# Rework of the weight-sum preparation for the down projection's first chunk, with matching changes to the up projection's factor sources, PSUM bank homes and issue order

A Trainium2 kernel in Tile, reviewed for correctness before it was run.

## The reference

~~~python
import math
import jax, jax.numpy as jnp
from jax import lax
import numpy as np
D_MODEL = 2048
BATCH = 1
SEQ = 512
DEPTH = 1
CHUNK = 64
LEFT_CHUNKS = 8
BAND = LEFT_CHUNKS + 1
MIX_WIDTH = D_MODEL
ATTN_WIDTH = MIX_WIDTH // 2
POOL_WIDTH = MIX_WIDTH - ATTN_WIDTH
HEAD_DIM = 128
N_HEADS = ATTN_WIDTH // HEAD_DIM
REL_CLIP = 128
POOL_WINDOWS = (2, 4, 8, 16)
N_POOL_GROUPS = len(POOL_WINDOWS)
POOL_GROUP = POOL_WIDTH // N_POOL_GROUPS
IN_WIDTH = 3 * ATTN_WIDTH + POOL_WIDTH
D_FF = 5632
CONV_WIDTH = 3
NORM_EPS = 1e-6
kernel_name = "hybrid_chunked_attn_multiscale_pool_convffn"
def rms_norm(x, g):
    xf = x.astype(jnp.float32)
    y = xf * lax.rsqrt(jnp.mean(xf * xf, axis=-1, keepdims=True) + NORM_EPS)
    return (y * g.astype(jnp.float32)).astype(x.dtype)
def _band_bias_index():
    q_pos = np.arange(CHUNK) + LEFT_CHUNKS * CHUNK
    k_pos = np.arange(BAND * CHUNK)
    rel = np.clip(q_pos[:, None] - k_pos[None, :], -REL_CLIP, REL_CLIP)
    return (rel + REL_CLIP).astype(np.int32)
def chunked_attention(q, k, v, rel_bias):
    B, S, H, Dh = q.shape
    N = S // CHUNK
    qc = q.reshape(B, N, CHUNK, H, Dh)
    pad = ((0, 0), (LEFT_CHUNKS * CHUNK, 0), (0, 0), (0, 0))
    kc = jnp.pad(k, pad).reshape(B, N + LEFT_CHUNKS, CHUNK, H, Dh)
    vc = jnp.pad(v, pad).reshape(B, N + LEFT_CHUNKS, CHUNK, H, Dh)
    scale = 1.0 / math.sqrt(Dh)
    scores = jnp.concatenate(
        [jnp.einsum('bnqhd,bnkhd->bnhqk', qc, kc[:, j:j + N],
                    preferred_element_type=jnp.float32) for j in range(BAND)],
        axis=-1) * scale
    bias = rel_bias.astype(jnp.float32)[:, _band_bias_index()]
    scores = scores + bias[None, None]
    key_chunk = np.repeat(np.arange(BAND), CHUNK)
    valid = (jnp.arange(N)[:, None] + key_chunk[None, :]) >= LEFT_CHUNKS
    scores = jnp.where(valid[None, :, None, None, :], scores, jnp.float32(-1e30))
    probs = jax.nn.softmax(scores, axis=-1).astype(v.dtype)
    out = 0.0
    for j in range(BAND):
        out = out + jnp.einsum('bnhqk,bnkhd->bnqhd',
                               probs[..., j * CHUNK:(j + 1) * CHUNK], vc[:, j:j + N])
    return out.reshape(B, S, H, Dh)
def multiscale_pool(u, pool_w, pool_scale):
    B, S, _ = u.shape
    uf = u.astype(jnp.float32)
    cs = jnp.cumsum(uf, axis=1)
    pos_count = jnp.arange(1, S + 1, dtype=jnp.float32)
    groups = []
    for g, w in enumerate(POOL_WINDOWS):
        sl = slice(g * POOL_GROUP, (g + 1) * POOL_GROUP)
        csg = cs[..., sl]
        shifted = jnp.pad(csg, ((0, 0), (w, 0), (0, 0)))[:, :S]
        count = jnp.minimum(pos_count, jnp.float32(w))[None, :, None]
        groups.append((csg - shifted) / count - uf[..., sl])
    pooled = jnp.stack(groups, axis=2).astype(u.dtype)
    mixed = jnp.einsum('bsgc,gcd->bsgd', pooled, pool_w).reshape(B, S, POOL_WIDTH)
    return mixed * pool_scale
def causal_dwconv(u, conv_w, conv_b):
    S = u.shape[1]
    up = jnp.pad(u, ((0, 0), (CONV_WIDTH - 1, 0), (0, 0)))
    out = conv_b
    for t in range(CONV_WIDTH):
        out = out + up[:, t:t + S] * conv_w[t]
    return out
def setup_inputs(seed: int = 0) -> dict:
    key = jax.random.key(seed)
    ks = jax.random.split(key, 16)
    f32 = jnp.float32
    nrm = lambda k, shape, s: jax.random.normal(k, shape, f32) * s
    gain = lambda k, n: 1.0 + 0.02 * jax.random.normal(k, (DEPTH, n), f32)
    return {
        "x": nrm(ks[0], (BATCH, SEQ, D_MODEL), 1.0),
        "pre_mix_g": gain(ks[1], D_MODEL),
        "w_in": nrm(ks[2], (DEPTH, D_MODEL, IN_WIDTH), D_MODEL ** -0.5),
        "rel_bias": nrm(ks[3], (DEPTH, N_HEADS, 2 * REL_CLIP + 1), 0.1),
        "pool_w": nrm(ks[4], (DEPTH, N_POOL_GROUPS, POOL_GROUP, POOL_GROUP), POOL_GROUP ** -0.5),
        "pool_scale": gain(ks[5], POOL_WIDTH),
        "w_o": nrm(ks[6], (DEPTH, MIX_WIDTH, D_MODEL), MIX_WIDTH ** -0.5),
        "post_mix_g": gain(ks[7], D_MODEL),
        "pre_ffn_g": gain(ks[8], D_MODEL),
        "w_up": nrm(ks[9], (DEPTH, D_MODEL, 2 * D_FF), D_MODEL ** -0.5),
        "conv_w": nrm(ks[10], (DEPTH, CONV_WIDTH, 2 * D_FF), CONV_WIDTH ** -0.5),
        "conv_b": nrm(ks[11], (DEPTH, 2 * D_FF), 0.01),
        "w_down": nrm(ks[12], (DEPTH, D_FF, D_MODEL), D_FF ** -0.5),
        "post_ffn_g": gain(ks[13], D_MODEL),
    }
def reference(x, pre_mix_g, w_in, rel_bias, pool_w, pool_scale, w_o, post_mix_g,
              pre_ffn_g, w_up, conv_w, conv_b, w_down, post_ffn_g):
    B, S, _ = x.shape
    for l in range(DEPTH):
        h = rms_norm(x, pre_mix_g[l])
        z = h @ w_in[l]
        q = z[..., :ATTN_WIDTH].reshape(B, S, N_HEADS, HEAD_DIM)
        k = z[..., ATTN_WIDTH:2 * ATTN_WIDTH].reshape(B, S, N_HEADS, HEAD_DIM)
        v = z[..., 2 * ATTN_WIDTH:3 * ATTN_WIDTH].reshape(B, S, N_HEADS, HEAD_DIM)
        u = z[..., 3 * ATTN_WIDTH:]
        a = chunked_attention(q, k, v, rel_bias[l]).reshape(B, S, ATTN_WIDTH)
        p = multiscale_pool(u, pool_w[l], pool_scale[l])
        m = jnp.concatenate([a, p], axis=-1) @ w_o[l]
        x = x + rms_norm(m, post_mix_g[l])
        h = rms_norm(x, pre_ffn_g[l])
        up = causal_dwconv(h @ w_up[l], conv_w[l], conv_b[l])
        y = (jax.nn.gelu(up[..., :D_FF], approximate=True) * up[..., D_FF:]) @ w_down[l]
        x = x + rms_norm(y, post_ffn_g[l])
    return x
_drawn_inputs = setup_inputs
def setup_inputs(seed=0):
    import zlib
    import numpy as np
    out = dict(_drawn_inputs(seed))
    spreads = {}
    factors = {'pre_mix_g': 3.249,
     'rel_bias': 5.425,
     'pool_scale': 3.342,
     'post_mix_g': 3.428,
     'pre_ffn_g': 3.434,
     'conv_b': 6.831,
     'post_ffn_g': 4.813}
    for name, (base, spread) in spreads.items():
        noise = np.random.default_rng([zlib.crc32(name.encode()), seed]).standard_normal(out[name].shape)
        drawn = base * np.exp(spread * noise) if base else spread * noise
        out[name] = __import__('jax').numpy.asarray(drawn.astype(out[name].dtype))
    for name, factor in factors.items():
        out[name] = (out[name] * factor).astype(out[name].dtype)
    return out
~~~

## The kernel before

This version passed the check below.

Parts that the change does not touch are left out, as marked.

~~~python
import math
from contextlib import ExitStack
import concourse.bass as bass
import concourse.tile as tile
from concourse import mybir
from concourse._compat import with_exitstack
from concourse.masks import make_identity
F32 = mybir.dt.float32
F32R = mybir.dt.float32r
AF = mybir.ActivationFunctionType
ALU = mybir.AluOpType
AX = mybir.AxisListType
P = 128
S = 512
D = 2048
NT = S // P
KD = D // P
CHUNK = 64
HEADS = 8
DH = 128
ATTN = HEADS * DH
WINDOWS = (2, 4, 8, 16)
F = 5632
KF = F // P
EPS = 1e-6
WARM = 9
NU = KF // 2
EARLY = 5
PAIRED = EARLY - 1
CU = 4
AHEAD = 3
T = S // 2
SCALE = 1.0 / math.sqrt(DH)
PAD = 16
V_PREMIX = 0
V_POSTMIX = V_PREMIX + KD
V_PREFFN = V_POSTMIX + KD
V_PSCALE = V_PREFFN + KD
V_CONV = V_PSCALE + 8
V_ALL = V_CONV + 4 * 2 * KF
# ... lines 41 to 44 left out
class Weights:
    def __init__(self, specs, load, ahead):
        self.specs, self.load, self.ahead, self.tiles, self.used = specs, load, ahead, [], 0
    def prefetch(self, n=None):
        upto = min(len(self.specs), self.used + (self.ahead if n is None else n))
        while len(self.tiles) < upto:
            self.tiles.append(self.load(*self.specs[len(self.tiles)]))
    def get(self, name, ahead=None):
        assert self.specs[self.used][0] == name, (self.specs[self.used][0], name)
        self.used += 1
# ... lines 55 to 59 left out
def encoder_layer(ctx: ExitStack, tc: tile.TileContext, x, xT, vecs, rel, post_mix, post_ffn,
# ... lines 61 to 63 left out
    const = ctx.enter_context(tc.tile_pool(name="const", bufs=1))
    phase = ctx.enter_context(ExitStack())
    big = phase.enter_context(tc.tile_pool(name="big", bufs=1))
    mixing = ctx.enter_context(ExitStack())
    acc = mixing.enter_context(tc.tile_pool(name="acc", bufs=1))
    psum = ctx.enter_context(tc.tile_pool(name="psum", bufs=1, space=bass.MemoryType.PSUM))
    singles = ctx.enter_context(ExitStack())
    def upper(name, stack):
        return stack.enter_context(tc.tile_pool(name=name, bufs=1, space=bass.MemoryType.PSUM, reuse_waits="tile"))
    upper_pool = upper("psb", singles)
    dram = ctx.enter_context(tc.tile_pool(name="dram", bufs=1, space=bass.MemoryType.DRAM))
    cycle = list(range(8))
    def bank(name, at=None):
# ... lines 77 to 80 left out
        return pool.tile([P, 512], F32, tag=f"ps{at}", bufs=1, name=name)
    def acc8(name, which, dt=F32):
        return acc.tile([P, 2048], dt, tag="acc" + which, bufs=2, name=name)
    def raw4(name):
        return big.tile([P, 1024], F32, tag="raw", bufs=6, name=name)
    def w4(name):
        return big.tile([P, 1024], F32R, tag="w4", bufs=8, name=name)
    vec = const.tile([P, V_ALL], F32, name="vec")
    nc.sync.dma_start(vec[:, :V_CONV], vecs[:, :V_CONV])
    ident = const.tile([P, P], F32, name="ident")
    make_identity(nc, ident)
    ones = const.tile([P, 1], F32, name="ones")
    nc.vector.memset(ones, 1.0)
    early = const.tile([P, P], F32, name="early")
    nc.vector.memset(early, 0.0)
    table = const.tile([P, 1], F32, name="table")
    nc.scalar.activation(table, ones, AF.Copy)
    mhalf = const.tile([P, NT], F32, name="mhalf")
# ... lines 99 to 102 left out
    def col(v, i):
        return vec[:, v + i:v + i + 1]
    def split(hi, lo, src, scale=None):
        if scale is None:
            rounded = nc.scalar.activation(hi, src, AF.Copy)
# ... lines 108 to 112 left out
        return rounded.ins
    def load_w(name, src, a, b, ring=w4):
        n = a * b
        raw, hi, lo = raw4(name + "r"), ring(name + "h"), ring(name + "l")
        load_w.last = nc.sync.dma_start(raw[:, :n].rearrange("p (a b) -> p a b", a=a), src).ins
        split(hi[:, :n], lo[:, :n], raw[:, :n])
        return tuple(v[:, :n].rearrange("p (a b) -> p a b", a=a) for v in (hi, lo))
    def mm3(ps, l, r, first, last):
        nc.tensor.matmul(ps, l[0], r[0], start=first, stop=False)
        nc.tensor.matmul(ps, l[0], r[1], start=False, stop=False)
        nc.tensor.matmul(ps, l[1], r[0], start=False, stop=last)
    def whole(name):
        return big.tile([P, 8 * S], F32R, tag="hT", bufs=4, name=name)
    def hT4(name, shape):
        return whole(name).rearrange("p (s a b) -> p s a b", s=2, a=shape)
    def factor8(v, a):
        return v.rearrange("p (a s b) -> p s a b", s=2, a=a)
    def blk(hT, kb, sl=slice(None)):
        return tuple(hT[kb // 4][:, part, kb % 4, sl] for part in range(2))
    def part(w, *idx):
# ... lines 133 to 166 left out
    wo_sum = {i: dram.tile([ATTN, ATTN], F32, name=f"wo_sum{i}") for i in (5, 7, 6, 3)}
    wo_factor = {1: wo_quarter(0, 0), 2: wo_quarter(0, 1), 4: wo_quarter(1, 1), **wo_sum}
    WO_ORDER = 1, 2, 6, 7, 4, 5, 3
# ... lines 170 to 173 left out
    def wo_sums():
        def piece(src, r):
            return src[r * 256:(r + 1) * 256, :]
        steps = [(5, wo_quarter(1, 1), 0), (7, wo_quarter(0, 0), 0), (5, wo_quarter(1, 0), 1), (7, wo_quarter(1, 0), 1),
# ... lines 178 to 189 left out
    R = const.tile([P, S], F32, name="R")
    rt = const.tile([P, NT], F32, name="rt")
    const.tile([P, 40], F32, name="place")
# ... lines 193 to 221 left out
    with tc.tile_pool(name="p1", bufs=2, reuse_waits="tile") as p1:
        def t512(tag, dt=F32, bufs=2):
            return p1.tile([P, S], dt, tag=tag, bufs=bufs, name=tag)
# ... lines 225 to 234 left out
        recip = p1.tile([P, len(WINDOWS), PAD], F32, name="recip", bufs=1)
# ... lines 236 to 239 left out
        pth = p1.tile([P, 1408], F32R, tag="pth", bufs=1, name="pth")
        ptl = p1.tile([P, 1408], F32R, tag="ptl", bufs=1, name="ptl")
        PT_AT, PT_Q = (0, 512, 896, 1152), (0, P, 2 * P, 2 * P)
# ... lines 243 to 287 left out
        def scores(h):
# ... lines 289 to 295 left out
            for t in range(NT):
# ... lines 297 to 301 left out
                nm = p1.tile([P, 1], F32, tag="st", bufs=16, name="nm")
                nc.vector.tensor_reduce(nm, s[:, :n], axis=AX.X, op=ALU.max, negate=True)
                sm = p1.tile([P, 1], F32, tag="st", bufs=16, name="sm")
                nc.scalar.activation(s[:, :n], s[:, :n], AF.Exp, bias=nm, accum_out=sm)
                rs = p1.tile([P, 1], F32, tag="st", bufs=16, name="rs")
# ... lines 307 to 331 left out
        def pool_keep(g, j, ps):
            w = WINDOWS[g]
            u = p1.tile([P, PAD + S], F32, tag="u", bufs=2, name="u")
# ... lines 335 to 337 left out
            while step < w:
                nxt = p1.tile([P, PAD + S], F32, tag="us", bufs=2, name="us")
# ... lines 340 to 343 left out
            edge = p1.tile([P, PAD], F32, tag="uf", bufs=2, name="uf")
# ... lines 345 to 411 left out
        GROUPS = (0, 4), (4, 2), (6, 2)
# ... lines 413 to 430 left out
        def mf(i, k0, n, v):
            put(wo_f[i], k0, n, v)
        def at(f, kb, sl=slice(None)):
            return tuple(f[kb // 4][:, half, kb % 4, sl] for half in range(2))
        def second(k0, n):
# ... lines 436 to 472 left out
        X = new_banks("mx", 0)
# ... lines 474 to 481 left out
    NC = (NU - 2) // CU
    H, C = S // 2, D // 2
    gd = [[dram.tile([P, CU, 2, H], F32, name=f"gd{c}_{i}") for i in range(2)] for c in range(NC)]
    gd_last = [dram.tile([P, 2, S], F32, name=f"gd{u}") for u in (NU - 2, NU - 1)]
    sums = {n: dram.tile([2 * P, C], F32, name=f"sum{n}") for n in ("11", "16", "53", "74", "57")}
    ctx.enter_context(tc.tile_pool(name="edge", bufs=1, side="right")).tile([P, 56], F32, name="edge")
    pr = ctx.enter_context(tc.tile_pool(name="pr", bufs=2, side="right", reuse_waits="tile"))
    ps_ = phase.enter_context(tc.tile_pool(name="side", bufs=1, side="right", reuse_waits="tile"))
    later, turns = {}, {}
    def side(name):
        return ps_.tile([P, S], F32, tag="side", bufs=1, name=name)
    def right_tile(tag, name, dt=F32R):
        n = turns[tag] = turns.get(tag, -1) + 1
        if later and n % (2 + LATER[tag]) >= 2:
            return later[tag](name, dt)
        return pr.tile([P, CU, S], dt, tag=tag, bufs=2, name=name)
    LATER = {"raw1": 1, "wh": 2, "wl": 1}
    def raw1(name, dt=F32):
        return right_tile("raw1", name, dt)
    def in_turn(dest, src):
        with tc.issue_after(in_turn.last):
            in_turn.last = nc.sync.dma_start(dest, src).ins
        return in_turn.last
    in_turn.last = load_w.last
    def w_block(j, l, c=0, cs=slice(0, C)):
        r = 256 * CU * c
        return w_down[r:r + 256 * CU, l * C + cs.start:l * C + cs.stop].rearrange(
            "(u j p) n -> p u j n", j=2, p=P)[:, :, j, :]
    wd_sum = {i: dram.tile([P, CU, C], F32, name=f"wd_sum{i}") for i in (5, 7, 6, 4)}
    def wd_sums():
        for n, src, add in ((5, w_block(0, 0), 0), (7, w_block(0, 1), 0), (5, w_block(0, 1), 1), (7, w_block(1, 1), 1),
                            (6, wd_sum[5], 0), (6, w_block(1, 1), 1), (4, wd_sum[6], 0), (4, w_block(1, 0), 1)):
            for u in range(CU):
                if add:
                    with tc.issue_after(factors.last_add):
                        nc.gpsimd.dma_start(wd_sum[n][:, u, :], src[:, u, :], accum_op=ALU.add)
                else:
                    with tc.issue_after(factors.last_load):
                        nc.sync.dma_start(wd_sum[n][:, u, :], src[:, u, :])
                yield
    def right(c, cc):
        cs = slice(cc * S, (cc + 1) * S)
        def load(j, l, ring=None):
            b = (ring or (later["raw2"] if j else raw1))(f"b{j}{l}")
            (nc.sync.dma_start if c > 1 else in_turn)(b, w_block(j, l, c, cs))
            return b
        def first_chunk(i):
            if i in (1, 2):
                return ahead.pop((cc, i), None) or load(i - 1, 0, raw1)
            b = (raw1 if i in (7, 3) else later["raw2"])(f"b{i}")
            in_turn(b, w_block(1, 1, c, cs) if i == 3 else wd_sum[i][:, :, cs])
            return b
        b = {}
        order = yield
        while True:
            i = order
            if i < 0 and c:
                b[11] = load(0, 0)
            elif i < 0:
                ahead[cc, -i] = first_chunk(-i)
            if i < 0:
                order = yield
                continue
            if c == 0:
                v = first_chunk(i)
            else:
                for jl in {1: (11, 12), 5: (11, 12), 7: (22,), 6: (22,), 3: (22,), 2: (21,), 4: (21,)}[i]:
                    if jl not in b:
                        b[jl] = load(jl // 10 - 1, jl % 10 - 1)
                for n, into, other in ((5, 11, 12), (7, 12, 22), (6, 11, 22), (4, 21, 11)):
                    if i == n:
                        nc.vector.tensor_add(b[into], b[into], b[other])
                v = b[{1: 11, 5: 11, 7: 12, 6: 11, 2: 21, 3: 22, 4: 21}[i]]
            if not later and len(firsts) < 2:
                pair = whole("b").rearrange("p (s u n) -> p s u n", s=2, u=CU)
                hi, lo = pair[:, 0], pair[:, 1]
            else:
                hi, lo = right_tile("wh", "bh"), right_tile("wl", "bl")
            split(hi, lo, v)
            order = yield hi, lo
    ORDER, LAST_ORDER = (1, 5, 7, 6, 2, 3, 4), (1, 2, 5, 7, 6, 3, 4)
# ... lines 563 to 565 left out
    DEST = {1: "16", 5: "57", 7: "57", 6: "16", 2: "11", 3: "53", 4: "74"}
    ADDED = {2: 1, 3: 5, 4: 7}
    kept, begun, ahead = {}, set(), {}
    def multiply(l, r):
        ps = [bank(f"p{t}") for t in range(2)]
        for u in range(CU):
            for t in range(2):
                mm3(ps[t], part(l, u, slice(t * P, (t + 1) * P)), part(r, u), u == 0, u == CU - 1)
        return ps
    def keep_product(c, cc, i, ps):
        if i in ADDED:
            v = u = kept.pop((cc, ADDED[i]))
            if i == 2 and (not c or order_of(c, cc) is LAST_ORDER):
                v = later["part"]("part")
# ... lines 580 to 593 left out
    x2d = [dram.tile([P, D], F32, name=f"x2d{t}") for t in range(2, NT)]
    def hold(tag, name, dt=F32R):
        return pr.tile([P, CU, S], dt, tag=tag, bufs=2, name=name)
# ... lines 597 to 600 left out
    class Factors:
        AHEAD, LOOK = 4, 6
        def __init__(self):
            n = 2 * NU
            self.order = [(k, i) for k in range(EARLY) for i in (1, 2)]
            self.order += [(0, 5), (0, 7), (1, 5), (0, 6), (1, 7), (1, 6), (0, 3), (1, 3), (0, 4), (1, 4)]
            self.order += [(j, i) for i in (4, 7, 5, 6, 3) for j in (2, 3)]
            for k in range(EARLY - 1, n):
                late = [(k - 1, 6), (k - 1, 3)]
                if k < EARLY:
                    o = [(k, 4), (k, 5), (k + 1, 4), (k, 7)]
                elif k == n - 1:
                    o = [(k, 4), (k, 1), (k, 5), (k, 2), *late, (k, 6), (k, 7)]
                else:
                    o = [(k, 4), (k, 1), (k, 2), *late, (k, 5), (k, 7)][k == EARLY:]
                self.order += o
            self.order += [(n - 1, 3)]
            self.last = n - 1
            self.alone = *range(EARLY), n - 1
            self.raw, self.made, self.loaded, self.used = {}, [], 0, 0
            self.held = {"x": [], "r": []}
            self.homes = []
        def block(self, k, m, kh):
            return w_up[k // 2, k % 2, m, kh]
        def source(self, k, i):
            if i == 1:
                return "y"
            if i == 2:
                return "z"
            if i == 7:
                return "v" if k < EARLY else "y"
            if i in (6, 3) and k in (2, 3):
                return "v"
            return "w" if i == 4 and k in self.alone else "x"
        LOADS = {"x": (1, 1), "w": (1, 1), "y": (0, 0), "z": (0, 1), "v": (1, 0), "u": (0, 1)}
        def ahead(self, k, v):
            self.raw[k, "x"] = v
            nc.sync.dma_start(v, self.block(k, 1, 1))
            self.add(k, "x", 1, 0)
        def load(self, k, i):
            what = "u" if i == 3 and k in (1, 2, 3, 4) else self.source(k, i)
            if (k, what) in self.raw:
                return True
            in_x = what == "x" and k >= 2 or what == "w" and k == self.last
            held, n = (self.held["x"], 3) if in_x else (self.held["r"], 6)
            if len(held) >= n and held[-n] in self.raw:
                return False
            if in_x and p3 is None:
                return False
            held.append((k, what))
            v = raw_x("wx") if in_x else raw4("w" + what)
            self.last_load = in_turn(v, self.block(k, *self.LOADS[what]))
            self.raw[k, what] = v
            if what == "x" and k in self.alone:
                self.add(k, "x", 1, 0)
            if what == "v":
                self.add(k, "v", 0, 0)
            return True
        def add(self, k, what, m, kh):
            self.last_add = nc.gpsimd.dma_start(self.raw[k, what], self.block(k, m, kh), accum_op=ALU.add).ins
        def make(self, k, i):
            early, what = k < EARLY, self.source(k, i)
            v = self.raw[k, what]
            if i == 6 and k in (2, 3):
                nc.vector.tensor_add(v, v, self.raw.pop((k, "w")))
            if i == 3 and k:
                nc.vector.tensor_add(v, v, self.raw.pop((k, "u" if early else "z")))
            hi, lo = self.homes.pop(0) if self.homes else (w4("wfh"), w4("wfl"))
            split(hi, lo, v)
            if i == 4 and k not in self.alone:
                self.add(k, "x", 1, 0)
            elif i == 1 and not early:
                self.add(k, "y", 1, 0)
            elif i == 5 and k not in (2, 3):
                self.add(k, "x", 0, 0)
            elif i == 6 and not k:
                self.add(k, "x", 0, 1)
            elif not (i == 6 or i == 2 and not early or i in (4, 7) and k in (2, 3)):
                del self.raw[k, what]
            self.made.append(tuple(v.rearrange("p (a b) -> p a b", a=8) for v in (hi, lo)))
        def prefetch(self, n):
            upto = self.used + n + max(0, 2 - self.used)
            while n > 0 and len(self.made) < min(len(self.order), upto):
                self.look(upto + self.LOOK)
                self.make(*self.order[len(self.made)])
            if n > 0:
                self.look(upto + self.LOOK)
        def begin(self, homes):
            self.homes = homes
            while self.homes:
                self.look(len(self.made) + 1)
                self.make(*self.order[len(self.made)])
        def look(self, upto):
            while self.loaded < min(len(self.order), upto) and self.load(*self.order[self.loaded]):
                self.loaded += 1
        def get(self, n=AHEAD):
            self.used += 1
            self.prefetch(0)
            self.prefetch(n)
            v, self.made[self.used - 1] = self.made[self.used - 1], None
            return v
    def flat(v):
        return v.rearrange("p a b -> p (a b)")
    p3, factors = None, Factors()
    banks, gates, zs, t57, pairs = {}, {}, {}, {}, None
    end = factors.last
    def raw_x(name):
        return p3.tile([P, 1024], F32, tag="x", bufs=3, name=name)
    HOMES = {(0, "12"): 4, (1, "12"): 5, (2, "12"): 6, (3, "12"): 7, (4, "12"): 3,
             (0, "57"): 0, (1, "57"): 1, (2, "57"): 0, (3, "57"): 2,
             (0, "6"): 2, (1, "6"): 4, (2, "6"): 4,
             (0, "34"): 2, (1, "34"): 0, (2, "34"): 5, (3, "34"): 1}
    def half_bank(k, i):
        tag = {5: "57", 7: "57", 1: "12", 2: "12", 6: "6", 3: "34", 4: "34"}[i]
        if (k, i) == (3, 6):
            return banks[2, "6"][0], slice(T, S)
        if (k, tag) not in banks:
            banks[k, tag] = bank(f"q{tag}_{k}", HOMES[k, tag]),
        return banks[k, tag][0], slice(T, S) if i in (7, 2, 4) else slice(0, T)
    def pair_bank(k, i):
        tag = "57" if i in (5, 7) else "34"
        if (k, tag) not in banks:
            n = 2 if tag == "57" else k % 2
            banks[k, tag] = pairs.tile([P, 2, S], F32, tag=f"pair{n}", bufs=1, name=f"q{tag}_{k}")
        return banks[k, tag][:, int(i in (7, 4)), :]
    def begin_z(k):
        z = zs[k] = flat(new_z())
        q12 = banks.pop((k, "12"))[0]
        nc.scalar.activation(z[:, 3 * T:], q12[:, :T], AF.Copy)
        nc.vector.tensor_add(z[:, :T], q12[:, T:], z[:, 3 * T:])
    def begin_one(k):
        z, q1 = flat(new_z()), banks.pop((k, "1"))
        zs[k] = z
        nc.scalar.activation(z[:, 3 * T:], q1[:, :T], AF.Copy)
        nc.vector.tensor_add(z[:, 3 * T:], q1[:, T:], z[:, 3 * T:])
    def begin_two(k):
        z, q2 = zs[k], banks.pop((k, "2"))
        nc.vector.tensor_add(z[:, :T], q2[:, :T], z[:, 3 * T:])
        nc.vector.tensor_add(z[:, :T], q2[:, T:], z[:, :T])
    def keep_pair(k):
        q57 = banks.pop((k, "57"))
        t57[k] = v = side("t57").rearrange("p (a b) -> p a b", a=2)
        copied = nc.scalar.activation(v, q57[:, :, :T], AF.Copy).ins
        return copied, nc.vector.tensor_add(v, q57[:, :, T:], v).ins
    def finish_six(k):
        z, q6, t = zs[k], banks.pop((k, "6")), t57.pop(k)
        v2 = z[:, 3 * T:]
        for half in range(2):
# ... lines 749 to 752 left out
    def done_bank(k, tag):
        return banks.pop((k, tag))[0]
    def begin_first():
        a, b = zs[0] = R, side("z0")
        q12 = done_bank(0, "12")
        nc.scalar.activation(b[:, T:], q12[:, :T], AF.Copy)
        nc.vector.tensor_add(a[:, :T], q12[:, T:], b[:, T:])
    def keep_first():
        a, b = zs[0]
        q6, q57 = done_bank(0, "6"), done_bank(0, "57")
        nc.vector.tensor_add(b[:, T:], q6[:, :T], b[:, T:])
        nc.vector.tensor_add(a[:, T:], q57[:, :T], b[:, T:])
        nc.vector.tensor_add(b[:, :T], q57[:, T:], b[:, T:])
        nc.vector.tensor_add(b[:, T:], q57[:, :T], b[:, :T])
    def keep_six(k):
        if k not in zs:
            begin_z(k)
        z = zs[k]
        if k == 3:
            q6 = done_bank(2, "6")[:, T:]
        elif k == 2:
            q6 = banks[2, "6"][0]
        else:
            q6 = done_bank(k, "6")
        q57, v2 = done_bank(k, "57"), z[:, 3 * T:]
        nc.vector.tensor_add(v2, q6[:, :T], v2)
        nc.vector.tensor_add(z[:, T:3 * T].rearrange("p (a b) -> p a b", a=2),
                             q57.rearrange("p (a b) -> p a b", a=2),
                             v2[:, None, :].to_broadcast([P, 2, T]))
        nc.vector.tensor_add(v2, q57[:, :T], z[:, 2 * T:3 * T])
    def both(f, kb):
        return f[kb // 4][:, :, kb % 4, :]
    def seven(k, i):
        w = factors.get(Factors.AHEAD - {(end - 1, 5): 1, (end - 1, 7): 2}.get((k, i), 0))
        if k < PAIRED or k == PAIRED and i < 3:
            ps, half = half_bank(k, i)
            for kb in range(8):
                mm3(ps[:, half], part(w, kb), at(h_f[i], kb), kb == 0, kb == 7)
            return
        if i in (1, 2, 6):
            ps = banks[k, str(i)] = bank(f"q{i}_{k}", int(i == 2))
        else:
            ps = pair_bank(k, i)
# ... lines 796 to 804 left out
    for i, tag in ((7, "wl"), (4, "wh")):
        wo_f[i] = hold_factor(tag, f"mf{i}")
    pp, gain = hold_rows("raw1", "pp")
    nc.sync.dma_start(gain, post_mix[None, :].to_broadcast([P, D]))
    for group in GROUPS:
        mf(7, *group, quarter(0, 1, *group))
    for group in GROUPS:
        mf(4, *group, quarter(1, 0, *group))
    with tc.tile_pool(name="p2", bufs=1, reuse_waits="tile") as p2:
        ssq = p2.tile([P, NT, 4], F32, name="ssq")
        ssq2 = p2.tile([P, NT, 2], F32, name="ssq2")
        rms = [[p2.tile([P, 1], F32, name=f"r{n}{t}") for t in range(NT)] for n in "mx"]
# ... lines 817 to 856 left out
        def load_x(t):
            xs = hold_rows("wl", f"x{t}")
            for j in range(2):
                nc.sync.dma_start(xs[j], x[(2 * t + j) * P:(2 * t + j + 1) * P, :])
            return xs
        def norm(t, j, xs, engines):
            v, r = m[2 * t + j], rms[0][2 * t + j]
            rstd2(r, ssq[:, 2 * t + j, :])
            for c in range(2):
                cs = slice(c * C, (c + 1) * C)
                nc.vector.scalar_tensor_tensor(v[:, cs], v[:, cs], r, xs[j][:, cs], op0=ALU.mult, op1=ALU.add)
                nc.scalar.activation(xs[j][:, cs], v[:, cs], AF.Square, accum_out=ssq2[:, 2 * t + j, c:c + 1])
            r = rms[1][2 * t + j]
            rstd2(r, ssq2[:, 2 * t + j, :])
            xn = hold("wh", f"xn{t}{j}", F32).rearrange("p a b -> p (a b)")
            for c in range(2):
                cs = slice(c * C, (c + 1) * C)
                if engines[c] == "A":
                    nc.scalar.activation(xn[:, cs], v[:, cs], AF.Copy, scale=r)
                else:
                    nc.vector.tensor_scalar_mul(xn[:, cs], v[:, cs], r)
            nc.sync.dma_start(x2d[j] if t else out[j * P:(j + 1) * P, :], v)
            return xn
        def turned(t, xn, first):
            h = [acc8(f"h{k}{t}", "AB"[t]).rearrange("p (a b) -> p a b", a=8) for k in range(2)]
            for q in range(8):
                ps = bank(f"xt{t}_{q}", first + q % (3 if t else 4))
                for i in range(2):
                    for j in range(2):
                        at_ = i * T + j * P
                        nc.tensor.transpose(ps[:, at_:at_ + P], xn[j][:, (2 * q + i) * P:(2 * q + i + 1) * P], ident)
                for i in range(2):
                    kb = 2 * q + i
                    nc.scalar.activation(h[kb // 8][:, kb % 8, :], ps[:, i * T:(i + 1) * T], AF.Copy,
                                         scale=col(V_PREFFN, kb))
                if t == 0 and q % 2:
# ... lines 893 to 897 left out
        for n, first_bank in ((2, 4), (6, 0), (7, 4), (4, 0)):
            B = new_banks(f"m{n}", first_bank)
# ... lines 900 to 903 left out
            if n == 7:
                xs = load_x(0)
                early_x = hold("raw1", "wx", F32).rearrange("p (j a) b -> p j (a b)", j=2)
                for k in range(2):
                    factors.ahead(k, early_x[:, k, :])
        xn = [norm(0, j, xs, "AA") for j in range(2)]
        xs = load_x(1)
        gT = [[eight(f"gT0{k}") for k in range(2)], None]
        turning = turned(0, xn, 4)
        for n in (5, 3):
            B = new_banks(f"m{n}", 4 if n == 5 else 0)
            for cc in range(2):
                late = (lambda q: h0.append(next(turning))) if n == 3 else None
                h0, ps = [], [B[cc, t] for t in range(2)]
                if (n, cc) == (3, 0):
                    late_h = whole("gT10")
                    homes = late_h.rearrange("p (i s n) -> p i s n", i=2, s=2)
                    factors.begin([(homes[:, i, 0, :], homes[:, i, 1, :]) for i in range(2)])
                if (n, cc) == (3, 1):
                    xn = []
                    def after(t):
                        mixed(3, 1, t, ps[t])
                        xn.append(norm(1, t, xs, "AA"))
                    wo_last(ps, late, after)
                    continue
                wo_product(n, cc, ps, late)
                for t in range(2):
                    mixed(n, cc, t, ps[t])
        gT[1] = [eight("gT10", late_h), eight("gT11")]
        h_f = {1: gT[0][0], 2: gT[0][1], 5: gT[1][0], 3: gT[1][1]}
        turning = turned(1, xn, 0)
        for k, i in factors.order[:2 * EARLY]:
            seven(k, i)
            if (k, i) == (1, 1):
                begin_first()
            for _ in range({(3, 1): 2, (3, 2): 3, (4, 1): 3}.get((k, i), 0)):
                h1 = next(turning)
        h0 = h0[-1]
        for i, tag in ((7, "wl"), (6, "wh"), (4, "raw1")):
            h_f[i] = hold_factor(tag, f"h{i}")
        def pieces(op):
            return [op(*(h[k][:, k0:k0 + 4, :] for k in range(2) for h in (h0, h1))) for k0 in (0, 4)]
        def combine(i, op):
            for k0, v in zip((0, 4), pieces(op)):
                put(h_f[i], k0, 4, v)
        def minus(a, b, out):
            nc.vector.tensor_sub(out, a, b)
            return out
        def minus_sum(a, b, out):
            nc.vector.scalar_tensor_tensor(out, a, -1.0, b, op0=ALU.mult, op1=ALU.subtract)
            return out
        rest = iter(factors.order[2 * EARLY:])
        combine(5, lambda b11, b12, b21, b22: minus(b11, b12, b11))
        combine(7, lambda b11, b12, b21, b22: minus(b22, b12, b12))
        seven(*next(rest))
        combine(6, lambda b11, b12, b21, b22: minus_sum(b11, b22, b11))
        pieces(lambda b11, b12, b21, b22: minus_sum(b11, b21, b21))
        seven(*next(rest))
        combine(3, lambda b11, b12, b21, b22: b22)
        seven(*next(rest))
        seven(*next(rest))
        keep_first()
        combine(4, lambda b11, b12, b21, b22: b21)
    mixing.close()
    p3 = phase.enter_context(tc.tile_pool(name="p3", bufs=2, reuse_waits="tile"))
    def taps(z, b, c):
        v = [col(V_CONV, 4 * b + i) for i in range(4)]
        nc.scalar.activation(c, z, AF.Identity, scale=v[2], bias=v[3])
        nc.vector.scalar_tensor_tensor(c[:, 1:], z[:, :S - 1], v[1], c[:, 1:], op0=ALU.mult, op1=ALU.add)
        nc.vector.scalar_tensor_tensor(c[:, 2:], z[:, :S - 2], v[0], c[:, 2:], op0=ALU.mult, op1=ALU.add)
    def new_z():
        return p3.tile([P, 2, S], F32, tag="z", name="z")
    def gate(u, z):
        a = p3.tile([P, 2, S], F32, tag="ca", name="ca")
# ... lines 978 to 981 left out
    def product(u, g, z):
        for j in range(2):
            c = p3.tile([P, S], F32, tag="cb", name="cb")
            taps(z[j], KF + 2 * u + j, c)
            nc.vector.tensor_mul(g[:, j, :], g[:, j, :], c)
        if u < NC * CU:
            for i in range(2):
                nc.gpsimd.dma_start(gd[u // CU][i][:, u % CU, :, :], g[:, :, i * H:(i + 1) * H])
        else:
            nc.gpsimd.dma_start(gd_last[u - NC * CU], g)
    def rows_of(z):
        return z if isinstance(z, tuple) else (z[:, :S], z[:, S:])
    def keep_all(k):
        z = zs.pop(k)
        if k == 0:
            q34 = done_bank(k, "34")
            for v, half in ((z[0][:, T:], slice(0, T)), (z[1][:, :T], slice(T, S))):
                nc.vector.tensor_add(v, q34[:, half], v)
        elif k < PAIRED:
            nc.vector.tensor_add(z[:, T:3 * T], done_bank(k, "34"), z[:, T:3 * T])
        else:
            q34, v = banks.pop((k, "34")), z[:, T:3 * T].rearrange("p (a b) -> p a b", a=2)
            for half in range(2):
                nc.vector.tensor_add(v, q34[:, :, half * T:(half + 1) * T], v)
        u = k // 2
        if k == end:
            with tc.issue_after(split.low):
                product(u, gates.pop(u), rows_of(z))
        elif k % 2:
            product(u, gates.pop(u), rows_of(z))
        else:
            gates[u] = gate(u, rows_of(z))
    def first_left():
        def load(i, j):
            v = raw4(f"a{i}{j}").rearrange("p (u n) -> p u n", u=CU)
            in_turn(v, gd[0][i][:, :, j, :])
            return v
        def parts(v):
            hi, lo = (w4(f"a{p}").rearrange("p (u n) -> p u n", u=CU) for p in "hl")
            split(hi, lo, v)
            return hi, lo
        for j in range(2):
            yield parts(load(0, j))
    for _ in range(2):
        new_z()
    for _ in range(2):
        p3.tile([P, 2, S], F32, tag="ca", name="ca")
# ... lines 1029 to 1033 left out
    def next_first():
        cc, i = ORDER0[len(firsts)]
        r = rights[cc].send(i)
        firsts.append((cc, i, firsts[i - 1][2] if cc else next(lefts), r))
    up_banks, done = ctx.enter_context(ExitStack()), {}
    summing = wd_sums()
    for k, i in rest:
        if k == PAIRED and pairs is None:
            begin_z(k)
            singles.close()
            pairs = up_banks.enter_context(
                tc.tile_pool(name="pairs", bufs=1, space=bass.MemoryType.PSUM, reuse_waits="tile"))
            for n in (1, 2, 0):
                pairs.tile([P, 2, S], F32, tag=f"pair{n}", bufs=1, name="place")
        seven(k, i)
        if k > PAIRED and i == 1:
            begin_one(k)
        if k > PAIRED and i == 2:
            begin_two(k)
        done.setdefault(k, set()).add(i)
        if i == 1 and k > EARLY:
            next(summing, None)
        if k >= PAIRED and i in (5, 7) and {5, 7} <= done[k]:
            copied, added = keep_pair(k)
            if k == end - 1:
                with tc.issue_after(copied), tc.issue_after(added):
                    factors.prefetch(Factors.AHEAD)
        if (k, i) == (end, 7):
            finish_six(k)
            next_first()
        if (k, i) == (end, 4):
            for n in (1, 2):
                rights[0].send(-n)
        if (k, i) in ((end, 2), (end - 1, 3)):
            with tc.issue_after(split.last), tc.issue_after(split.low):
                next_first()
        if (k, i) == (end - 1, 3):
            for n in (1, 2):
                rights[1].send(-n)
        if (k, i) == (2, 6):
            continue
        if i == 6:
            if k == 3:
                keep_six(2)
            if k < PAIRED:
                keep_six(k)
            elif k < end:
# ... lines 1081 to 1096 left out
    with tc.tile_pool(name="p4", bufs=2, reuse_waits="tile") as p4:
        def ring(tag, shape, n):
            return lambda name, dt=F32: p4.tile([P, *shape], dt, tag=tag, bufs=n, name=name)
# ... lines 1100 to 1108 left out
        def left(c):
            def load(i):
                g = half_g(f"gc{i}")
                (nc.sync.dma_start if c > 1 else in_turn)(g, gd[c][i])
# ... lines 1113 to 1119 left out
            while True:
# ... lines 1121 to 1132 left out
                i = yield hi, lo
        def factors():
            nonlocal right_split
            for c in range(NC):
# ... lines 1137 to 1209 left out
        def piece(tag, bufs, n=S):
            return p4.tile([P, n], F32, tag=tag, bufs=bufs, name=tag)
        parts, scaled, ssqs, befores = [[] for _ in range(NT)], [[] for _ in range(NT)], {}, {}
        def last(t, cols):
            ps = bank(f"yl{t}")[:, :cols.stop - cols.start]
            for i in range(2):
# ... lines 1216 to 1281 left out
def kernel(x, pre_mix_g, w_in, rel_bias, pool_w, pool_scale, w_o, post_mix_g,
# ... lines 1283 to 1305 left out
    for name, a in ins.items():
        a = np.ascontiguousarray(a)
        arrays[f"in_{name}"] = a
        aps.append(nc.dram_tensor(f"in_{name}", a.shape, mybir.dt.from_np(a.dtype), kind="ExternalInput").ap())
    out = nc.dram_tensor("out_0", (S, D), F32, kind="ExternalOutput").ap()
# ... lines 1311 to 1315 left out
~~~

## The change

The change halves the DRAM accumulation traffic for the first `w_down` chunk. Only the first column half still takes its seven-product sums from `wd_sum`, while the second half loads its blocks and adds them on VectorE, as later chunks do. The last up-projection row reuses the `w` and `y` tiles instead of another accumulating DMA. Bank homes, prefetch depth and issue edges are adjusted so that evacuations and splits overlap better around the switch to paired banks.

~~~diff
--- before.py
+++ after.py
@@ -506,19 +506,21 @@
     def w_block(j, l, c=0, cs=slice(0, C)):
         r = 256 * CU * c
         return w_down[r:r + 256 * CU, l * C + cs.start:l * C + cs.stop].rearrange(
             "(u j p) n -> p u j n", j=2, p=P)[:, :, j, :]
-    wd_sum = {i: dram.tile([P, CU, C], F32, name=f"wd_sum{i}") for i in (5, 7, 6, 4)}
+    wd_sum = {i: dram.tile([P, CU, S], F32, name=f"wd_sum{i}") for i in (5, 7, 6, 4)}
     def wd_sums():
-        for n, src, add in ((5, w_block(0, 0), 0), (7, w_block(0, 1), 0), (5, w_block(0, 1), 1), (7, w_block(1, 1), 1),
-                            (6, wd_sum[5], 0), (6, w_block(1, 1), 1), (4, wd_sum[6], 0), (4, w_block(1, 0), 1)):
-            for u in range(CU):
+        def block(j, l):
+            return w_block(j, l, 0, slice(0, S))
+        for n, src, add in ((5, block(0, 0), 0), (7, block(0, 1), 0), (5, block(0, 1), 1), (7, block(1, 1), 1),
+                            (6, wd_sum[5], 0), (6, block(1, 1), 1), (4, wd_sum[6], 0), (4, block(1, 0), 1)):
+            for u in range(0, CU, 2):
                 if add:
                     with tc.issue_after(factors.last_add):
-                        nc.gpsimd.dma_start(wd_sum[n][:, u, :], src[:, u, :], accum_op=ALU.add)
+                        nc.gpsimd.dma_start(wd_sum[n][:, u:u + 2, :], src[:, u:u + 2, :], accum_op=ALU.add)
                 else:
                     with tc.issue_after(factors.last_load):
-                        nc.sync.dma_start(wd_sum[n][:, u, :], src[:, u, :])
+                        nc.sync.dma_start(wd_sum[n][:, u:u + 2, :], src[:, u:u + 2, :])
                 yield
     def right(c, cc):
         cs = slice(cc * S, (cc + 1) * S)
         def load(j, l, ring=None):
@@ -526,27 +528,27 @@
             (nc.sync.dma_start if c > 1 else in_turn)(b, w_block(j, l, c, cs))
             return b
         def first_chunk(i):
             if i in (1, 2):
-                return ahead.pop((cc, i), None) or load(i - 1, 0, raw1)
+                return ahead.pop(i, None) or load(i - 1, 0, raw1)
             b = (raw1 if i in (7, 3) else later["raw2"])(f"b{i}")
-            in_turn(b, w_block(1, 1, c, cs) if i == 3 else wd_sum[i][:, :, cs])
+            in_turn(b, w_block(1, 1, c, cs) if i == 3 else wd_sum[i])
             return b
         b = {}
         order = yield
         while True:
             i = order
-            if i < 0 and c:
-                b[11] = load(0, 0)
-            elif i < 0:
-                ahead[cc, -i] = first_chunk(-i)
             if i < 0:
+                if c or cc:
+                    b[{1: 11, 2: 21}[-i]] = load(-i - 1, 0, raw1)
+                else:
+                    ahead[-i] = first_chunk(-i)
                 order = yield
                 continue
-            if c == 0:
+            if c == cc == 0:
                 v = first_chunk(i)
             else:
-                for jl in {1: (11, 12), 5: (11, 12), 7: (22,), 6: (22,), 3: (22,), 2: (21,), 4: (21,)}[i]:
+                for jl in {1: (11, 12)[:1 + (c > 0)], 5: (11, 12), 7: (22,), 6: (22,), 3: (22,), 2: (21,), 4: (21,)}[i]:
                     if jl not in b:
                         b[jl] = load(jl // 10 - 1, jl % 10 - 1)
                 for n, into, other in ((5, 11, 12), (7, 12, 22), (6, 11, 22), (4, 21, 11)):
                     if i == n:
@@ -628,10 +630,10 @@
             if i == 2:
                 return "z"
             if i == 7:
                 return "v" if k < EARLY else "y"
-            if i in (6, 3) and k in (2, 3):
-                return "v"
+            if i in (6, 3) and k in (2, 3, self.last):
+                return "v" if k < EARLY else "w"
             return "w" if i == 4 and k in self.alone else "x"
         LOADS = {"x": (1, 1), "w": (1, 1), "y": (0, 0), "z": (0, 1), "v": (1, 0), "u": (0, 1)}
         def ahead(self, k, v):
             self.raw[k, "x"] = v
@@ -660,23 +662,23 @@
             self.last_add = nc.gpsimd.dma_start(self.raw[k, what], self.block(k, m, kh), accum_op=ALU.add).ins
         def make(self, k, i):
             early, what = k < EARLY, self.source(k, i)
             v = self.raw[k, what]
-            if i == 6 and k in (2, 3):
-                nc.vector.tensor_add(v, v, self.raw.pop((k, "w")))
+            if i == 6 and k in (2, 3, self.last):
+                nc.vector.tensor_add(v, v, self.raw.pop((k, "w")) if early else self.raw[k, "y"])
             if i == 3 and k:
                 nc.vector.tensor_add(v, v, self.raw.pop((k, "u" if early else "z")))
             hi, lo = self.homes.pop(0) if self.homes else (w4("wfh"), w4("wfl"))
             split(hi, lo, v)
             if i == 4 and k not in self.alone:
                 self.add(k, "x", 1, 0)
             elif i == 1 and not early:
                 self.add(k, "y", 1, 0)
-            elif i == 5 and k not in (2, 3):
+            elif i == 5 and k not in (2, 3, self.last):
                 self.add(k, "x", 0, 0)
             elif i == 6 and not k:
                 self.add(k, "x", 0, 1)
-            elif not (i == 6 or i == 2 and not early or i in (4, 7) and k in (2, 3)):
+            elif not (i == 6 or i == 2 and not early or i in (4, 7) and k in (2, 3) or i == 4 and k == self.last):
                 del self.raw[k, what]
             self.made.append(tuple(v.rearrange("p (a b) -> p a b", a=8) for v in (hi, lo)))
         def prefetch(self, n):
             upto = self.used + n + max(0, 2 - self.used)
@@ -705,12 +707,12 @@
     banks, gates, zs, t57, pairs = {}, {}, {}, {}, None
     end = factors.last
     def raw_x(name):
         return p3.tile([P, 1024], F32, tag="x", bufs=3, name=name)
-    HOMES = {(0, "12"): 4, (1, "12"): 5, (2, "12"): 6, (3, "12"): 7, (4, "12"): 3,
-             (0, "57"): 0, (1, "57"): 1, (2, "57"): 0, (3, "57"): 2,
+    HOMES = {(0, "12"): 4, (1, "12"): 5, (2, "12"): 6, (3, "12"): 7, (4, "12"): 1,
+             (0, "57"): 0, (1, "57"): 3, (2, "57"): 0, (3, "57"): 2,
              (0, "6"): 2, (1, "6"): 4, (2, "6"): 4,
-             (0, "34"): 2, (1, "34"): 0, (2, "34"): 5, (3, "34"): 1}
+             (0, "34"): 2, (1, "34"): 0, (2, "34"): 5, (3, "34"): 3}
     def half_bank(k, i):
         tag = {5: "57", 7: "57", 1: "12", 2: "12", 6: "6", 3: "34", 4: "34"}[i]
         if (k, i) == (3, 6):
             return banks[2, "6"][0], slice(T, S)
@@ -730,10 +732,10 @@
         nc.vector.tensor_add(z[:, :T], q12[:, T:], z[:, 3 * T:])
     def begin_one(k):
         z, q1 = flat(new_z()), banks.pop((k, "1"))
         zs[k] = z
-        nc.scalar.activation(z[:, 3 * T:], q1[:, :T], AF.Copy)
-        nc.vector.tensor_add(z[:, 3 * T:], q1[:, T:], z[:, 3 * T:])
+        begin_one.copied = nc.scalar.activation(z[:, 3 * T:], q1[:, :T], AF.Copy).ins
+        begin_one.added = nc.vector.tensor_add(z[:, 3 * T:], q1[:, T:], z[:, 3 * T:]).ins
     def begin_two(k):
         z, q2 = zs[k], banks.pop((k, "2"))
         nc.vector.tensor_add(z[:, :T], q2[:, :T], z[:, 3 * T:])
         nc.vector.tensor_add(z[:, :T], q2[:, T:], z[:, :T])
@@ -762,9 +764,9 @@
         q6, q57 = done_bank(0, "6"), done_bank(0, "57")
         nc.vector.tensor_add(b[:, T:], q6[:, :T], b[:, T:])
         nc.vector.tensor_add(a[:, T:], q57[:, :T], b[:, T:])
         nc.vector.tensor_add(b[:, :T], q57[:, T:], b[:, T:])
-        nc.vector.tensor_add(b[:, T:], q57[:, :T], b[:, :T])
+        return nc.vector.tensor_add(b[:, T:], q57[:, :T], b[:, :T]).ins
     def keep_six(k):
         if k not in zs:
             begin_z(k)
         z = zs[k]
@@ -782,9 +784,9 @@
         nc.vector.tensor_add(v2, q57[:, :T], z[:, 2 * T:3 * T])
     def both(f, kb):
         return f[kb // 4][:, :, kb % 4, :]
     def seven(k, i):
-        w = factors.get(Factors.AHEAD - {(end - 1, 5): 1, (end - 1, 7): 2}.get((k, i), 0))
+        w = factors.get(Factors.AHEAD - {(PAIRED, 7): 1, (EARLY, 1): 2, (end - 1, 5): 1, (end - 1, 7): 2}.get((k, i), 0))
         if k < PAIRED or k == PAIRED and i < 3:
             ps, half = half_bank(k, i)
             for kb in range(8):
                 mm3(ps[:, half], part(w, kb), at(h_f[i], kb), kb == 0, kb == 7)
@@ -876,12 +878,12 @@
                 else:
                     nc.vector.tensor_scalar_mul(xn[:, cs], v[:, cs], r)
             nc.sync.dma_start(x2d[j] if t else out[j * P:(j + 1) * P, :], v)
             return xn
-        def turned(t, xn, first):
+        def turned(t, xn, homes):
             h = [acc8(f"h{k}{t}", "AB"[t]).rearrange("p (a b) -> p a b", a=8) for k in range(2)]
             for q in range(8):
-                ps = bank(f"xt{t}_{q}", first + q % (3 if t else 4))
+                ps = bank(f"xt{t}_{q}", homes[q % len(homes)])
                 for i in range(2):
                     for j in range(2):
                         at_ = i * T + j * P
                         nc.tensor.transpose(ps[:, at_:at_ + P], xn[j][:, (2 * q + i) * P:(2 * q + i + 1) * P], ident)
@@ -908,9 +910,9 @@
                     factors.ahead(k, early_x[:, k, :])
         xn = [norm(0, j, xs, "AA") for j in range(2)]
         xs = load_x(1)
         gT = [[eight(f"gT0{k}") for k in range(2)], None]
-        turning = turned(0, xn, 4)
+        turning = turned(0, xn, (4, 5, 6, 7))
         for n in (5, 3):
             B = new_banks(f"m{n}", 4 if n == 5 else 0)
             for cc in range(2):
                 late = (lambda q: h0.append(next(turning))) if n == 3 else None
@@ -930,9 +932,9 @@
                 for t in range(2):
                     mixed(n, cc, t, ps[t])
         gT[1] = [eight("gT10", late_h), eight("gT11")]
         h_f = {1: gT[0][0], 2: gT[0][1], 5: gT[1][0], 3: gT[1][1]}
-        turning = turned(1, xn, 0)
+        turning = turned(1, xn, (0, 2, 3))
         for k, i in factors.order[:2 * EARLY]:
             seven(k, i)
             if (k, i) == (1, 1):
                 begin_first()
@@ -956,15 +958,16 @@
         combine(5, lambda b11, b12, b21, b22: minus(b11, b12, b11))
         combine(7, lambda b11, b12, b21, b22: minus(b22, b12, b12))
         seven(*next(rest))
         combine(6, lambda b11, b12, b21, b22: minus_sum(b11, b22, b11))
-        pieces(lambda b11, b12, b21, b22: minus_sum(b11, b21, b21))
+        with tc.issue_after(split.low):
+            pieces(lambda b11, b12, b21, b22: minus_sum(b11, b21, b21))
         seven(*next(rest))
         combine(3, lambda b11, b12, b21, b22: b22)
         seven(*next(rest))
         seven(*next(rest))
-        keep_first()
-        combine(4, lambda b11, b12, b21, b22: b21)
+        with tc.issue_after(keep_first()):
+            combine(4, lambda b11, b12, b21, b22: b21)
     mixing.close()
     p3 = phase.enter_context(tc.tile_pool(name="p3", bufs=2, reuse_waits="tile"))
     def taps(z, b, c):
         v = [col(V_CONV, 4 * b + i) for i in range(4)]
@@ -1002,9 +1005,15 @@
         else:
             q34, v = banks.pop((k, "34")), z[:, T:3 * T].rearrange("p (a b) -> p a b", a=2)
             for half in range(2):
                 nc.vector.tensor_add(v, q34[:, :, half * T:(half + 1) * T], v)
+        if k == 2:
+            zs["kept"] = z
+            return
         u = k // 2
+        if k == 3:
+            gates[u] = gate(u, rows_of(zs.pop("kept")))
+            begin_z(PAIRED)
         if k == end:
             with tc.issue_after(split.low):
                 product(u, gates.pop(u), rows_of(z))
         elif k % 2:
@@ -1038,17 +1047,19 @@
     up_banks, done = ctx.enter_context(ExitStack()), {}
     summing = wd_sums()
     for k, i in rest:
         if k == PAIRED and pairs is None:
-            begin_z(k)
             singles.close()
             pairs = up_banks.enter_context(
                 tc.tile_pool(name="pairs", bufs=1, space=bass.MemoryType.PSUM, reuse_waits="tile"))
             for n in (1, 2, 0):
                 pairs.tile([P, 2, S], F32, tag=f"pair{n}", bufs=1, name="place")
         seven(k, i)
         if k > PAIRED and i == 1:
             begin_one(k)
+            if k == EARLY:
+                with tc.issue_after(begin_one.copied), tc.issue_after(begin_one.added):
+                    factors.prefetch(Factors.AHEAD - 1)
         if k > PAIRED and i == 2:
             begin_two(k)
         done.setdefault(k, set()).add(i)
         if i == 1 and k > EARLY:
~~~

## The check

The check is the build for the chip, then a run in the instruction-level simulator with its race detector on. The run must end, and the outputs must be finite and agree with the reference within bounds. The ways it can end:

A. it passes
B. a data race: two accesses to the same memory (SBUF, PSUM or DRAM) that nothing orders, a PSUM bank conflict among them
C. a semaphore race: a wait that different increments can meet, or an increment or clear that is not ordered with a wait and can change what the wait sees
D. deadlock or hang: instructions wait on each other for ever, whether the build finds the cycle, the simulator stops, or the run times out
E. NaN or inf turns up in an output or on the way
F. wrong values: finite, but they differ from the reference by more than the check allows
G. a read of memory that was never written or still holds another tile's data, or an access out of bounds
H. the build refuses the kernel: no space, an operand or instruction that the hardware rules do not allow, or a check of the builder such as low-precision accumulation
I. the chip stops the program with an error

## The review, before the run

**Least trusted: the `raw1` ring in `right(0, 1)`.** `right_tile` has two `pr` slots (`bufs=2`). It goes to the extra pool only when `later and n % (2 + LATER[tag]) >= 2`, which for `raw1` means n % 3 == 2 once `later` is filled.

The turns run as follows:
- After `(end, 4)`, `rights[0].send(-1)` and `send(-2)` take n=0 and n=1.
- After `(end - 1, 3)`, `rights[1].send(-1)` and `send(-2)` take n=2 and n=3. `later` appears to be filled only once `p4` is open, so both land in `pr`. They can, because products (0,1) and (0,2) have consumed n=0 and n=1.

Before the change, n=2 and n=3 were `ahead` tiles, each split once and then free. Now they are `b[11]` and `b[21]` of the second column half, through `load(-i - 1, 0, raw1)`. Both stay in `b`:
- `b[11]` is updated at i=5 and i=6, and read at i=4 by `(4, 21, 11)`.
- `b[21]` is split at i=2, and added to and split at i=4.

Item 4 is last in both `ORDER` and `LAST_ORDER`. Both `pr` slots are therefore pinned until product (1,4).

Before (1,4) the code still asks for more `raw1` tiles. The first half takes one for i=7 and one for i=3 (`raw1 if i in (7, 3)`). The second half takes `b[12]` at i=5, because `load(0, 1)` has j=0. The next turn is n=4, and 4 % 3 = 1, so it goes to `pr`, where no slot is free.

- If the first half runs first, n=4 is (0,7), n=5 goes to `later`, and `b[12]` is n=6, in `pr` again. (1,4) needs the i=5 sum, which needs `b[12]`, which queues behind n=4 in the tag.
- If the halves alternate or the second runs first, `b[12]` itself is n=4, or its load follows the blocked one in the `in_turn` chain.

In each case the slot waits for (1,4) and (1,4) waits for the slot. Any three consecutive turns send at least two to `pr`, so one extra hidden turn does not help. `(11, 12)[:1 + (c > 0)]` postpones `b[12]` but frees nothing. A scheduler that allocates slots would find this cycle during the build.

**Checked and found safe**
- `wd_sum` is `[P, CU, S]`, and `block(j, l)` gives `[P, 4, 512]`. The loop makes 8 × 2 = 16 yields against 38 calls of `next(summing, None)` for k = 6..43. Tracked DRAM dependencies order the copies and accumulates.
- The sums agree: 5 = b11+b12, 7 = b12+b22, 6 = 5+b22, 4 = 6+b21, on both paths.
- Last row: `w` is block (1,1), and `y` is (0,0)+(1,0) after its accumulate. `w + y` matches the old item 6, and adding `z` gives item 3. `w` is kept after i=4 and deleted at i=3. `y` survives until i=7, and `x` is dropped at i=5.
- Bank homes: `turned(1, xn, (0, 2, 3))` avoids bank 1, which now holds (4,"12"). Bank 3 serves the transposes, then (1,"57"), then (3,"34"), one after another.
- `z` ring: `keep_all(2)` stores z2. At `keep_all(3)` the gate reads z2 before `begin_z(PAIRED)` takes a third tile, so two slots suffice. This assumes that the hidden caller runs `keep_all(3)` before item (4,4), as the order of items suggests.
- `issue_after(split.low)`, `issue_after(keep_first())` and the `begin_one` edges point to earlier instructions. Those wait on earlier matmuls and not on the work being delayed.
- Prefetch: at (EARLY,1) `get` still leaves two factors made ahead, then `prefetch(AHEAD - 1)` resumes.
- Numerics: only the order of fp32 additions changes, which is negligible.

Remaining doubt: the hidden lines that fill `later` and fix the order of chunk 0.

A 0.13, B 0.02, C 0.01, D 0.77, E 0.01, F 0.03, G 0.01, H 0.02, I 0.00

Forecast: D

## The result

The version deadlocked.

~~~text
DeadlockException: Deadlock detected!
Tile b7_13153 (needed by I-13154, InstDMACopy from kernel.py::503) is waiting for a slot of tag 'raw1' of pool 'pr' (bufs=2); all of that tag's slots are held by b00_12905, b10_12907.
If the tiles on a line above must be live at the same time, raise bufs= for their tag or give some of them another tag.
  line 1322, in kernel: with tile.TileContext(nc) as tc:
~~~

## The repair

A later version passed the same check. Against the failing version:

~~~diff
--- before.py
+++ after.py
@@ -524,38 +524,38 @@
     def right(c, cc):
         cs = slice(cc * S, (cc + 1) * S)
         def load(j, l, ring=None):
             b = (ring or (later["raw2"] if j else raw1))(f"b{j}{l}")
             (nc.sync.dma_start if c > 1 else in_turn)(b, w_block(j, l, c, cs))
             return b
         def first_chunk(i):
             if i in (1, 2):
                 return ahead.pop(i, None) or load(i - 1, 0, raw1)
-            b = (raw1 if i in (7, 3) else later["raw2"])(f"b{i}")
+            b = later["raw1" if i in (7, 3) else "raw2"](f"b{i}")
             in_turn(b, w_block(1, 1, c, cs) if i == 3 else wd_sum[i])
             return b
         b = {}
         order = yield
         while True:
             i = order
             if i < 0:
                 if c or cc:
                     b[{1: 11, 2: 21}[-i]] = load(-i - 1, 0, raw1)
                 else:
                     ahead[-i] = first_chunk(-i)
                 order = yield
                 continue
             if c == cc == 0:
                 v = first_chunk(i)
             else:
                 for jl in {1: (11, 12)[:1 + (c > 0)], 5: (11, 12), 7: (22,), 6: (22,), 3: (22,), 2: (21,), 4: (21,)}[i]:
                     if jl not in b:
-                        b[jl] = load(jl // 10 - 1, jl % 10 - 1)
+                        b[jl] = load(jl // 10 - 1, jl % 10 - 1, later["raw1"] if (c, cc, jl) == (0, 1, 12) else None)
                 for n, into, other in ((5, 11, 12), (7, 12, 22), (6, 11, 22), (4, 21, 11)):
                     if i == n:
                         nc.vector.tensor_add(b[into], b[into], b[other])
                 v = b[{1: 11, 5: 11, 7: 12, 6: 11, 2: 21, 3: 22, 4: 21}[i]]
             if not later and len(firsts) < 2:
                 pair = whole("b").rearrange("p (s u n) -> p s u n", s=2, u=CU)
                 hi, lo = pair[:, 0], pair[:, 1]
             else:
                 hi, lo = right_tile("wh", "bh"), right_tile("wl", "bl")
@@ -1146,18 +1146,19 @@
             nonlocal right_split
             for c in range(NC):
                 ls, made = left(c), {}
                 rs = rights
                 if c:
                     rs = [right(c, cc) for cc in range(2)]
                     for r in rs:
                         next(r)
                 if c == 1:
+                    turns["raw1"] += 1
                     rs[0].send(-1)
                 if c:
                     next(ls)
                 for cc, i in [(cc, i) for cc in range(2) for i in order_of(c, cc)] if c else ORDER0[4:]:
                     r = rs[cc].send(i)
                     right_split = split.last
                     if (c, cc, i) == (0, 0, 5):
                         next(ls)
                     if i not in made:
~~~

## Which parts matter

Each of these was run through the same check:

- only the part of the repair at lines 533 to 533 (from `b = (raw1 if i in (7, 3) else later["raw2"])(f"b{i}")`) of the failing version: deadlocked, as before
- only the part of the repair at lines 552 to 552 (from `b[jl] = load(jl // 10 - 1, jl % 10 - 1)`) of the failing version: deadlocked, as before
- only the part of the repair at lines 1155 to 1155 (from `rs[0].send(-1)`) of the failing version: deadlocked, as before
- the repair without its part at lines 533 to 533 (from `b = (raw1 if i in (7, 3) else later["raw2"])(f"b{i}")`) of the failing version: deadlocked, as before
- the repair without its part at lines 552 to 552 (from `b[jl] = load(jl // 10 - 1, jl % 10 - 1)`) of the failing version: deadlocked, as before
- the repair without its part at lines 1155 to 1155 (from `rs[0].send(-1)`) of the failing version: passed the check

## Why

**Fault.** The change turned two short-lived tiles in a two-slot ring into long-lived ones, and later requests still go to that ring. These lines do it:

- `if c or cc:` with `b[{1: 11, 2: 21}[-i]] = load(-i - 1, 0, raw1)`
- `if c == cc == 0:`, which sends chunk 0's second column half down the branch that adds blocks on VectorE

Before the change, the tiles prefetched for both halves went into `ahead`. Each was split once and was then free.

**Holders.** In code order, `(end, 4)` sends -1 and -2 to `rights[0]`, which takes `raw1` turns 0 and 1. After `(end - 1, 3)` the same two sends go to `rights[1]`, which takes turns 2 and 3. Both pairs are named b00 and b10.

The holders in the message must be the second pair. Tiles of one tag are first written in code order, so if the first pair still held the slots, the second pair's b00 would be the waiter.

These tiles now stay in `b`. `b[11]` takes additions at items 5 and 6, and its last read is the item 4 addition `(4, 21, 11)`. `b[21]` is split at item 2 and again at item 4. Both slots are therefore held until item (1,4).

**Waiter.** `b7` comes later in code order. It is the first half's item 7, made by `(raw1 if i in (7, 3) else later["raw2"])(f"b{i}")`. On the printed lines it is turn 4, and 4 % 3 = 1 sends it to `pr`, where no slot is free.

Its load goes through `in_turn`, which puts every later chunk-0 load behind it in issue order. Item (1,4) needs `b[11]` with `b[12]` and `b[22]` added. `b[12]` is itself a `raw1` request. A load of either that comes after `b7` cannot be issued, so (1,4) never runs and the slots are never freed.

**Repair.** The runs show that two parts are both needed:

- Line 533 sends items 7 and 3 straight to `later["raw1"]`.
- Line 552 does the same for `b[12]` of the second half of chunk 0.

Each alone deadlocks, and the repair without either deadlocks.

With only line 533, `b[12]` becomes turn 4 and lands in `pr`. It then waits for tiles whose release needs the sum it feeds. With only line 552, `b7` is still turn 4 and waits as in the message. The messages of those runs are not printed, so these two traces rest on the code.

Together the parts leave no chunk-0 `raw1` turn after the two pinned tiles. This is a cure: the pinned tiles keep their lifetime, and the requests that met them now come from `later["raw1"]` instead.

`turns["raw1"] += 1` is not part of the cure. The repair without it passed, and alone it deadlocks. By the arithmetic it moves chunk 1's first `raw1` tile from turn 4 (`pr`) to turn 5 (`later`) and shifts every `raw1` turn after it by one.

The rest of the change is left as it was by a version that passes: the narrower `wd_sum` and its loop, `Factors`, `HOMES`, `turned`, the issue edges and `keep_all`. None of it asks for a `raw1` tile through `right_tile` or changes how long the two pinned ones are held.

**Not settled.** The tail of `ORDER0` and the slot count behind `later["raw1"]` are in left-out lines. So whether `b[12]` and `b[22]` are both requested after `b7`, and by which of the two chains (tag order or `in_turn`) the wait closes first, is inferred.

## On a chip

The fault does not reach a chip in this form: the `DeadlockException` comes from `with tile.TileContext(nc) as tc:`, while the kernel is being built, so no program is produced. It is still more than an objection of the checker, since by the code the blocked load and item (1,4) need each other. This rests on the tool message and the code.

## The review in hindsight

The review was right in letter and in cause. The step that decided it was following lifetimes through the new branch: "Both stay in `b`", then "Both `pr` slots are therefore pinned until product (1,4)", and then counting the next turn, "4 % 3 = 1, so it goes to `pr`, where no slot is free".

It also listed every later `raw1` request of chunk 0: items 7 and 3 of the first half, and `b[12]` of the second. Those are the requests that lines 533 and 552 of the repair move, and the runs show both lines are needed. Its remark that `(11, 12)[:1 + (c > 0)]` postpones `b[12]` but frees nothing agrees with this.

It left open which tile would be named, because the chunk-0 order is in left-out lines. The message names `b7`, which fits its case "If the first half runs first, n=4 is (0,7)". No real flaw shows in that argument.

## What to carry to other kernels

When a change keeps a prefetched tile for later sums instead of using it once, find its new last reader and count how many slots of its tag stay held until then. Then list every later request on that tag, computing which pool a rotating rule gives each one, and ask whether the last reader needs any of them. Loads chained in issue order spread one blocked request to all that follow. Check each requester separately: here moving items 7 and 3 alone, or `b[12]` alone, still deadlocked.
